# A change to a kernel

A Trainium2 kernel in raw Bass. Each change is traced through the code before it is run; then its result is given, and at the end why.

## The inputs

From the reference program:

~~~python
D_MODEL = 2048
BATCH = 1
SEQ = 256
DEPTH = 1
GRID_W = 64
CTX_LEN = 256
EPS = 1e-6
CONV_DIM = D_MODEL // 2
CONV_WIDTH = 31
SGU_DIM = D_MODEL // 2
SGU_CHUNK = 128
SGU_GROUPS = SGU_DIM // 128
NA_HEAD_DIM = 64
NA_HEADS = (D_MODEL // 2) // NA_HEAD_DIM
NA_DIM = NA_HEADS * NA_HEAD_DIM
NA_KH = 8
NA_KW = 16
N_BRANCH = 3
D_FF = 4 * D_MODEL
Q_OFF = 2 * CONV_DIM + 2 * SGU_DIM
K_OFF = Q_OFF + NA_DIM
V_OFF = K_OFF + NA_DIM
G_OFF = V_OFF + NA_DIM
IN_DIM = G_OFF + N_BRANCH * D_MODEL
NEG_INF = -1e30
DEPTH_2 = 2
CHUNK = 64
N_META = 16
Q_BLOCK = 128
N_MIXERS = 2
RMS_EPS = 1e-6
DA_HEADS = 8
DA_HEAD_DIM = D_MODEL // (2 * DA_HEADS)
DA_V_DIM = 2 * DA_HEAD_DIM
ROPE_THETA = 500000.0
ROPE_DIM = DA_HEAD_DIM // 4
POOL_WINDOWS = (2, 4, 8, 16)
POOL_GROUPS = len(POOL_WINDOWS)
POOL_GROUP_DIM = D_MODEL // POOL_GROUPS
N_ATTN_LAYERS = (DEPTH_2 + 1) // 2
N_POOL_LAYERS = DEPTH_2 // 2
_drawn_inputs = setup_inputs
def setup_inputs(seed=0):
    out = dict(first_inputs(seed))
    for name, value in second_inputs(seed + 1).items():
        if name != "x":
            out[name + "_2"] = value
    return out
def setup_inputs(seed=0):
    import zlib
    import numpy as np
    out = dict(_drawn_inputs(seed))
    spreads = {}
    factors = {'norm1_g': 2.981,
     'b_in': 7.701,
     'conv_b': 27.21,
     'conv_ln_g': 14.56,
     'conv_ln_b': 64.0,
     'sgu_ln_g': 6.454,
     'sgu_ln_b': 25.197,
     'sgu_b': 3.323,
     'na_rpb': 6.906,
     'b_o': 27.452,
     'b_ff1': 19.225,
     'b_ff2': 26.368,
     'attn_lambda_q1_2': 8.0,
     'norm2_g': 3.82}
    for name, (base, spread) in spreads.items():
        noise = np.random.default_rng([zlib.crc32(name.encode()), seed]).standard_normal(out[name].shape)
        drawn = base * np.exp(spread * noise) if base else spread * noise
        out[name] = jnp.asarray(drawn.astype(out[name].dtype))
    for name, factor in factors.items():
        out[name] = (out[name] * factor).astype(out[name].dtype)
    return out
~~~

## The kernel

This version passes the check below. Parts that the changes do not touch are left out, as marked.

~~~python
from contextlib import ExitStack
import numpy as np
import concourse.bass as bass
from concourse import mybir
F32 = mybir.dt.float32
F32R = mybir.dt.float32r
ALU = mybir.AluOpType
ACT = mybir.ActivationFunctionType
AX = mybir.AxisListType
D = 2048
# ... lines 11 to 16 stand in the diff
AHEAD = 3
MOD0 = (0, 4, 1, 5, 2, 6, 3, 7)
WHOLE = (2, 5)
NEARLY, NLEAD = 48, 4
NSTART = 64 + NLEAD
FIRST = 64 - 8 * len(WHOLE) + NLEAD
# ... lines 23 to 25 left out
NEG = -1e30
VECS = [("c", 16), ("cc", 16), ("b_mod", 96), ("n1g", 16), ("n2g", 16), ("b_in", 104), ("conv_b", 8),
        ("cln_g", 8), ("cln_b", 8), ("conv_w", 248), ("sln_g", 8), ("sln_b", 8), ("b_o", 16),
        ("b_ff1", 64), ("b_ff2", 16), ("fin_g", 16), ("pre_g", 32), ("post_g", 32), ("sub_g", 2),
# ... lines 30 to 41 left out
MEAN = dict(x=0, ctx=1, sgv_m=2, sgv=3, cv_m=4, cv=5, n2=6, s1=7, s2=8, on=9, z=17, pin=18, z2=19)
CHUNKS = {L: (0, 128, L - 128), T: (NM, L - 128)}
MCOL = 288
LAST = (5, 10, 14, 16)
ROW = dict(x=0, ctx=1, sgv_m=2, sgv=3, cv_m=4, cv=5, s1=6, on=7, z=15, z2=16)
# ... lines 47 to 54 left out
class Count:
    def __init__(self, sem):
        self.sem, self.n = sem, 0
    def up(self):
        self.n += 1
        return self.sem, 1
# ... lines 61 to 77 left out
def unit_plan():
    plan = []
    def full(name, m, kh=2):
# ... lines 81 to 94 left out
    for m in list(range(40 + NLEAD, 56)) + list(range(32, 40)) + list(range(24, 32)):
        full("w_in", m)
    for m in range(8):
        full("w_in", m)
        full("w_in", 8 + m)
    for m in range(16, 24):
        full("w_in", m)
    for g0, name in ((72, "w_sgu"), (88, "w_na"), (56, "w_conv")):
        for m in range(16):
            full("w_in", g0 + m)
            full(name, m, 1)
    for m in range(16):
        full("w_o", m)
    for c in range(4):
        if c == 0:
            lead("w_ff1", 0)
        for m in range(4 if c == 0 else 0, 16):
            full("w_ff1", 16 * c + m)
# ... lines 113 to 126 left out
    for h in range(8):
        for m in (16 + 2 * h, 17 + 2 * h, 2 * h, 2 * h + 1, 32 + 2 * h, 33 + 2 * h, 48 + 2 * h, 49 + 2 * h):
            full("w_ain", m)
    lead("w_aout", 0)
    for m in range(4, 16):
        full("w_aout", m)
    lead("w_pin", 0)
    for m in range(4, 32):
        full("w_pin", m)
# ... lines 136 to 138 left out
    for m in range(4, 16):
        full("w_pout", m)
# ... lines 141 to 179 left out
def build(nc, ar, out_d):
    ctx = ExitStack()
    with ctx:
        def sem(name):
            return ctx.enter_context(nc.semaphore(name))
        def sb(name, shape, dt=F32, stack=ctx, side="left"):
            return stack.enter_context(nc.sbuf_tensor(name, shape, dt, side=side))
        vec = sb("vec", [128, NVEC])
        cst = sb("cst", [128, NCONST])
        modv = sb("modv", [128, 128])
        vt = sb("vt", [128, 256])
        H = sb("H", [128, 16, L])
        over = ExitStack()
        extra, under, upon = [], [], []
# ... lines 194 to 202 stand in the diff
        his = [sb(f"hi{i}", [128, KU, 128], F32R) for i in range(NSPLIT)]
        los = [sb(f"lo{i}", [128, KU, 128], F32R) for i in range(NSPLIT)]
        tmp = [sb(f"tmp{i}", [128, L]) for i in range(7)]
        sqr = [sb(f"sqr{i}", [128, L]) for i in range(2)]
        ssum = sb("ssum", [128, L])
# ... lines 208 to 214 stand in the diff
            extra.append(sb(f"raw{NRAW + 2 + i}", [128, KU * 128], F32, first, "right"))
            upon.append(sb(f"upon{i}", [128, 12, T], F32, first, "right"))
        first.close()
        CH, CL = (sb(n, [128, 16, T], F32R, early, "right") for n in ("CH", "CL"))
        mrow = [sb(f"mrow{i}", [4, 512], F32, first, "right") for i in range(2)]
        CS = sb("CS", [128, 192], F32R, first, "right")
        comb = sb("comb", [128, 2], F32, first, "right")
        first.close()
        vf = [sb(f"vf{i}", [128, 512], F32, early, "right") for i in range(2)]
        phase = ExitStack()
        VTok = sb("VTok", [128, 4, 1024], F32, phase)
        extra.append(sb(f"raw{NRAW + 4}", [128, KU * 128], F32, first))
        first.close()
        raws += extra
        early.close()
# ... lines 230 to 236 stand in the diff
        brs = ExitStack()
        BH, BL = (sb(n, [128, 8, T], F32R, brs) for n in ("BH", "BL"))
        tg = [sb(f"tg{i}", [128, T], F32, brs) for i in range(3)]
# ... lines 240 to 246 stand in the diff
        SW = sb("SW", [32, 4, L], F32, late)
        VF = [sb(f"VF{i}", [128, 2, L], F32, late) for i in range(2)]
# ... lines 249 to 256 stand in the diff
        last.close()
        def dense(t):
            return t[:, :, :].rearrange("p k t -> p (k t)")[:, 0:16 * T].rearrange("p (k t) -> p k t", t=T)
        A1H, A1L, Y1H, Y1L = (dense(t) for t in (AH, AL, YH, YL))
        ctxv = G16[:, :].rearrange("p (k t) -> p k t", k=16)
# ... lines 262 to 267 stand in the diff
        M = G16[:, :].rearrange("p (m t) -> p m t", m=16)
        QK = [G16[:, 4 * L * i:4 * L * i + 4 * L].rearrange("p (j t) -> p j t", j=4) for i in range(2)]
        VK = [G16[:, 2176 + 768 * i:2944 + 768 * i].rearrange("p (j c) -> p j c", j=3) for i in range(2)]
        AT = G16[:, 3712:4096]
        G2 = G16[:, :].rearrange("p (m t) -> p m t", m=16)
        psum = [ctx.enter_context(nc.psum_tensor(f"ps{i}", [128, 512], F32)) for i in range(8)]
# ... lines 274 to 278 left out
        def col(name, i):
            o = VOFF[name] + i
            return vec[:, o:o + 1]
# ... lines 282 to 285 left out
            return ap.rearrange("p (r c) -> p r c", r=4)
        def turned(ap):
            return by_row(ap)[:, :, ::-1]
        def sumv(total, n):
            return total[:, L - n:L] if n == T else total[:, 0:n]
        s_vec, s_cst, s_x, s_meta, s_ctx, s_ws, s_bs, s_out = (
            sem(f"s_{n}") for n in ("vec", "cst", "x", "meta", "ctx", "ws", "bs", "out"))
        s_raw = [sem(f"s_raw{i}") for i in range(NRAW + NEXTRA)]
        s_rpb = [sem(f"s_rpb{i}") for i in range(3)]
        s_dve, s_act = sem("s_dve_chain"), sem("s_act_chain")
        s_hi, s_lo, s_unit, s_mod, s_modt, s_modv = (
            sem(f"s_{n}") for n in ("hi", "lo", "unit", "mod", "modt", "modv"))
        s_sq, s_add, s_mean, s_root, s_row = (sem(f"s_{n}") for n in ("sq", "add", "mean", "root", "row"))
        s_rt, s_rb, s_ah = sem("rt"), sem("rb"), sem("ah")
        s_tanh, s_silu, s_lamp, s_lam, s_lame, s_setup = (
            sem(f"s_{n}") for n in ("tanh", "silu", "lamp", "lam", "lame", "setup"))
        s_m0p, s_m0e, s_m0t, s_m0v, s_mx, s_hx, s_lx, s_cs, s_sqx = (
            sem(f"s_{n}") for n in ("m0p", "m0e", "m0t", "m0v", "mx", "hx", "lx", "cs", "sqx"))
        s_k, s_vf, s_vt, s_vtok, s_q, s_mask, s_qk, s_bias, s_max, s_exp, s_pn, s_ptr, s_pta, s_ptv, s_av, s_na = (
            sem(f"s_{n}") for n in ("k", "vf", "vt", "vtok", "q", "mask", "qk", "bias", "max", "exp", "pn", "ptr",
                                    "pta", "ptv", "av", "na"))
        s_ge, s_gm, s_gt, s_gd, s_sgv, s_xc, s_xn, s_vn = (
            sem(f"s_{n}") for n in ("ge", "gm", "gt", "gd", "sgv", "xc", "xn", "vn"))
        s_ga, s_gb, s_u, s_cv, s_cn, s_ct, s_cy = (sem(f"s_{n}") for n in ("ga", "gb", "u", "cv", "cn", "ct", "cy"))
        s_vnt, s_vq, s_sp, s_sy, s_sx, s_bh, s_bl = (sem(f"s_{n}") for n in ("vnt", "vq", "sp", "sy", "sx", "bh", "bl"))
        s_gate, s_br, s_madd, s_mix, s_yh, s_yl, s_wo, s_h, s_al, s_sh, s_shl = (
            sem(f"s_{n}") for n in ("gate", "br", "madd", "mix", "yh", "yl", "wo", "h", "al", "sh", "shl"))
        s_f1, s_fr, s_fh, s_fl, s_f2, s_fx, s_m1, s_m2, s_m3, s_m4, s_m5, s_l1, s_fin = (
            sem(f"s_{n}") for n in ("f1", "fr", "fh", "fl", "f2", "fx", "m1", "m2", "m3", "m4", "m5", "l1", "fin"))
        s_cp, s_si, s_st, s_sd, s_rope, s_vkt, s_vk, s_dq, s_dm, s_de, s_aa, s_att, s_at, s_amt, s_am = (
            sem(f"s_{n}") for n in ("cp", "si", "st", "sd", "rope", "vkt", "vk", "dq", "dm", "de", "aa", "att", "at",
                                    "amt", "am"))
        s_o, s_on, s_oy, s_ow, s_z, s_p1, s_px, s_ph, s_grp, s_gx, s_gh = (
            sem(f"s_{n}") for n in ("o", "on", "oy", "ow", "z", "p1", "px", "ph", "grp", "gx", "gh"))
# ... lines 320 to 324 left out
        raw_at, load_no, before, loads, last = [], [], [], [0] * (NRAW + NEXTRA), {}
# ... lines 326 to 355 left out
        block = ctx.enter_context(nc.Block())
        @block.sync
        def _(e):
            nxt = 0
            def block_in():
# ... lines 361 to 364 left out
                src = ar["w_mod"][m, h] if name in ("mod", "mod0", "mods") else ar[name][m, h]
                if before[nxt] is not None:
                    e.wait_ge(*raw_free[before[nxt]])
                e.dma_start(raws[raw_at[nxt]][:, :], src).then_inc(s_raw[raw_at[nxt]], 16)
                nxt += 1
            def bias_in(h):
                for half in range(2):
                    src = bass.AP(rel.tensor, rel.offset + (h * 15 + 5 - half) * 128, [[1, 64], [128, 6], [1, 64]])
                    e.dma_start(Bt[h % 3][64 * half:64 * half + 64, :, :], src).then_inc(s_rpb[h % 3], 16)
            unit = FIRST - 1
            def units(n):
                nonlocal unit
                for _ in range(n):
                    unit += 1
                    for _ in dve_at[unit]:
                        block_in()
            e.dma_start(vec[:, :], ar["vec"]).then_inc(s_vec, 16)
# ... lines 382 to 385 left out
            e.dma_start(H[:, :, NM:L], ar["x"]).then_inc(s_x, 16)
            for _ in range(4):
                block_in()
            e.dma_start(ctxv, ar["ctx"]).then_inc(s_ctx, 16)
            for _ in range(NSTART + NRAW + len(dve_at[FIRST - 1]) - 8):
                block_in()
            units(32 - NLEAD)
            e.dma_start(H[:, :, 0:NM], ar["meta"]).then_inc(s_meta, 16)
            e.wait_ge(s_vtok, 8)
            for h in range(3):
                bias_in(h)
            for n in range(38):
                units(1)
                u = n - 3
                if 0 <= u < 32 and u % 2 and 1 <= u // 2 < 14:
                    h = u // 2 + 2
                    e.wait_ge(s_bias, 2 * (h - 3) + 2)
                    bias_in(h)
            units(26)
            e.wait_ge(s_na, 16)
            e.dma_start(WS, ar["sgu_w"]).then_inc(s_ws, 16)
            e.dma_start(BSr, ar["sgu_b"].partition_broadcast(128)).then_inc(s_bs, 16)
            units(len(place_of) - unit - 1)
            for n, (k0, k1) in enumerate(zip((0, *LAST), LAST)):
                e.wait_ge(s_fin, n + 1)
# ... lines 411 to 413 left out
        def _(e):
# ... lines 415 to 520 left out
            lat = lambda k: [(A1H[:, k, :], A1L[:, k, :], slice(0, T))]
            both = lambda k: [(A1H[:, k, :], A1L[:, k, :], slice(0, T)), (CH[:, k, :], CL[:, k, :], slice(T, 2 * T))]
            def norms():
                for c, key in enumerate(("x", "ctx")):
# ... lines 525 to 587 left out
            def mod_turn(nb):
# ... lines 589 to 591 left out
                for j in range(4):
                    mm = e.matmul(XB[:, j:j + 1], macc[nb % 2][:, 128 * j:128 * j + 128], one, start=True, stop=True)
# ... lines 594 to 615 left out
            def attend(u):
                h, qt = u // 2, u % 2
                m, rs = h // 2, slice(64 * (h % 2), 64 * (h % 2) + 64)
# ... lines 619 to 623 left out
                e.matmul(s.ap[:, :], Q[rs, m, 128 * qt:128 * qt + 128], KA[rs, m, :], start=True,
# ... lines 625 to 633 left out
                tb.free = (s_ptv, h + 1) if qt else (s_pta, h + 1)
                yield
                if not qt:
# ... lines 637 to 641 left out
                for j in range(4):
                    mm = e.matmul(XB[rs, 0:T], VTok[:, j, 64 * h:64 * h + 64], PT[h % 2][:, j, :], start=(j == 0),
# ... lines 644 to 709 left out
            br = lambda k: [(BH[:, k, :], BL[:, k, :], slice(0, T))]
# ... lines 711 to 719 left out
            mixed = lambda k: [(Y1H[:, k, :], Y1L[:, k, :], slice(0, T))]
            for m in range(16):
                gemm(mixed, (s_wo, m + 1), ready=(lambda k: e.wait_ge(s_yl, k + 1)) if m == 0 else None)
            shifted = lambda k: [(AH[:, k, 0:T + 2], AL[:, k, 0:T + 2], slice(0, T + 2))]
            def h_ready(k):
                e.wait_ge(s_al, k + 1)
# ... lines 726 to 739 left out
                    gemm(mixed, sent(m))
            def last_norm():
                for _ in range(3):
                    yield
                mean("s1", 2048, T, last=ADD["s"] + 31)
# ... lines 745 to 751 stand in the diff
                e.wait_ge(s_al, 16 + k + 1)
                e.wait_ge(s_m5, 1)
            def diff_head(h):
                qk, vk, vfh = QK[h % 2], VK[h % 2], VF[h % 2]
                yield
# ... lines 757 to 781 left out
                for dst, src in ((0, A1[:, 16:144]), (128, A2[:, 16:144]), (256, A2[:, 144:L])):
                    mm = e.transpose(TB[:, dst:dst + 128], src, ident)
# ... lines 784 to 786 left out
                for c0, n, src in ((0, 16, A0), (16, 128, A1[:, 0:16]), (144, 128, A2[:, 0:16])):
                    mm = e.matmul(XB[0:16, c0:c0 + n], src, ident[0:n, 0:n], start=True, stop=True)
# ... lines 789 to 791 left out
                for d, b in ((0, s0), (1, s1)):
                    ds = slice(128 * d, 128 * d + 128)
                    opened(b)
                    e.wait_ge(s_am, h + 1)
                    e.matmul(b.ap[:, 0:L], vk[0:16, 0, ds], AM[:, :], start=True, stop=False, skip_group_check=True)
                    e.matmul(b.ap[:, NM:L], vk[:, 1, ds], AT[:, 0:T], start=False, stop=False, skip_group_check=True)
# ... lines 798 to 811 left out
            hr = spawn(head_runner())
            for h in range(8):
                for i in range(8):
                    gemm(full, (s_cp, 6 * h + i + 1) if i < 6 else (s_si, 2 * h + i - 5),
                         ready=a_ready if h == i == 0 else None)
# ... lines 817 to 823 stand in the diff
                while k >= 14 and hr in ticks.active:
                    tick()
                e.wait_ge(s_ow, k + 1)
            gemm_lead(yfull, lambda m: (s_z, m + 1), y_ready, joint=(0, 3))
            for m in range(4, 16):
                gemm(yfull, (s_z, m + 1))
# ... lines 830 to 837 left out
            gemm_lead(full, lambda m: (s_p1, m + 1), lambda k: e.wait_ge(s_al, 32 + k + 1), joint=(3, 3))
            for m in range(4, 16):
                gemm(full, (s_p1, m + 1))
            tail = lambda k: [(AH[:, k, NM:L], AL[:, k, NM:L], slice(0, T))]
            for m in range(16):
                gemm(tail, (s_si, 16 + m + 1))
            for g in range(4):
                for mp in range(2):
# ... lines 846 to 849 left out
                    for mi in range(2):
                        b = opened(bank[tile_at % 4])
                        tile_at += 1
                        for k in range(4):
                            kt = 4 * g + k
                            if mp == mi == 0:
                                e.wait_ge(s_al, 48 + kt + 1)
# ... lines 857 to 864 left out
            gemm_lead(lat, lambda m: (s_z, 16 + m + 1), lambda k: e.wait_ge(s_al, 64 + k + 1))
# ... lines 866 to 871 left out
        def _(e):
# ... lines 873 to 876 left out
            def first_part(i):
# ... lines 878 to 881 left out
                e.activation(his[u % NSPLIT][:, :, :], raws[raw_at[i]][:, :].rearrange("p (k m) -> p k m", k=KU),
                             ACT.Copy).then_inc(s_hi, 1)
# ... lines 884 to 893 left out
            def square(src, n, scale=1.0):
# ... lines 895 to 897 left out
                e.activation(sqr[n_sq % 2][:, 0:n], src, ACT.Square, scale=scale).then_inc(s_sq, 1)
# ... lines 899 to 917 left out
            def norms():
                e.wait_ge(s_cst, 16)
                for key, src, s_in in (("x", H[:, :, NM:L], s_x), ("ctx", ctxv, s_ctx)):
                    e.wait_ge(s_in, 16)
                    for j in range(4):
                        at = MEAN[key] * 4 + j
                        e.activation(squares[at], src[:, 4 * j:4 * j + 4, :], ACT.Square).then_inc(s_sqx, 1)
                        yield
                for key in ("x", "ctx"):
# ... lines 927 to 929 left out
                have.add("ctx")
            def mod0_out(r, nb):
# ... lines 932 to 936 left out
                e.activation(mrow[r % 2][:, :], SS[r % 2][0:4, :], ACT.Copy).then_inc(s_m0e, 1)
# ... lines 938 to 941 left out
            def modulate():
                n = 0
                for g in range(4):
                    while g not in have or 4 + g not in have or "ctx" not in have:
                        yield
                    yield
                    for k in range(4 * g, 4 * g + 4):
                        for hi in (A1H, CH):
                            e.wait_ge(s_mx, n + 1)
                            e.activation(hi[:, k, 0:T], tmp[n % 7][:, 0:T], ACT.Copy).then_inc(s_hx, 1)
# ... lines 952 to 965 left out
            def k_out(m):
# ... lines 967 to 969 left out
                e.activation(KA[:, m, :], acc[m % 4][:, :], ACT.Identity, bias=col("b_in", 40 + m)).then_inc(s_k, 1)
                yield
            def v_out(m):
# ... lines 973 to 977 left out
                e.activation(vf[m % 2][:, :], acc[m % 4][:, :], ACT.Identity,
                             bias=col("b_in", 48 + m)).then_inc(s_vf, 1)
# ... lines 980 to 984 left out
            def attend(u):
                h, qt = u // 2, u % 2
# ... lines 987 to 994 left out
                if not qt:
# ... lines 996 to 998 left out
                    e.activation(PT[h % 2][:, :, 0:128], TB[:, :].rearrange("p (j c) -> p j c", j=4),
                                 ACT.Copy).then_inc(s_pta, 1)
# ... lines 1001 to 1007 left out
            def q_out(m):
# ... lines 1009 to 1012 left out
                e.activation(turned(Q[:, m, :]), by_row(acc[m % 4][:, 0:T]), ACT.Identity, scale=0.125,
                             bias=vt[:, BQ + m:BQ + m + 1]).then_inc(s_q, 1)
                yield
            def gelu(g, done, t, bias):
# ... lines 1017 to 1024 left out
                e.activation(x[:, 0:T], acc[t % 4][:, 0:T], ACT.Identity, bias=bias)
# ... lines 1026 to 1036 left out
            for m in range(8):
                units(2)
                spawn(gelu(m, used["w_in", 24 + m, 0], m, col("b_in", 24 + m)))
# ... lines 1040 to 1042 left out
            def layer_norm(first, second, more=0):
                nonlocal n_root
                src = {"sgv": SGV, "cv": CV}[second]
# ... lines 1046 to 1050 left out
                e.activation(mean[:, 0:T], XB[:, 0:T], ACT.Copy).then_inc(s_root, 1)
# ... lines 1052 to 1054 left out
                for m in range(8):
                    e.wait_ge(s_xc, base + m + 1)
                    square(src[:, m, :], T)
# ... lines 1058 to 1063 left out
            def sgv_norm():
                yield from layer_norm("sgv_m", "sgv", 3)
                for m in range(8):
                    e.wait_ge(s_xn, m + 1)
                    e.activation(SGV[:, m, :], SGV[:, m, :], ACT.Identity, scale=col("sln_g", m),
                                 bias=col("sln_b", m)).then_inc(s_vn, 1)
# ... lines 1070 to 1072 left out
            def glu_out(m):
# ... lines 1074 to 1077 left out
                e.activation(x[:, 0:T], acc[2 * m % 4][:, 0:T], ACT.Identity, bias=col("b_in", m)).then_inc(s_ga, 1)
# ... lines 1079 to 1083 left out
            def conv_norm():
# ... lines 1085 to 1087 left out
                for m in range(8):
                    y, z = tmp[3 + m % 2], tmp[5 + m % 2]
                    e.wait_ge(s_cn, m + 1)
                    e.activation(y[:, 0:T], y[:, 0:T], ACT.Identity, scale=col("cln_g", m),
                                 bias=col("cln_b", m)).then_inc(*own.up())
                    e.wait_ge(own.sem, own.n)
# ... lines 1094 to 1103 left out
            def sgu_out(m):
# ... lines 1105 to 1109 left out
                e.activation(VQ[m % 4], TB[:, 0:T].rearrange("p (c q) -> p c q", c=2), ACT.Copy).then_inc(s_vq, 1)
                yield from gelu(8 + m, used["w_in", 16 + m, 0], m, col("b_in", 16 + m))
                yield
                e.wait_ge(s_sx, m + 1)
                e.activation(BH[:, m, :], tmp[3 + (8 + m) % 3][:, 0:T], ACT.Copy, scale=0.5).then_inc(s_bh, 1)
# ... lines 1115 to 1129 left out
            def mixed_out(m):
# ... lines 1131 to 1134 left out
                e.activation(Y1H[:, m, :], tmp[m % 3][:, 0:T], ACT.Copy, scale=0.5).then_inc(s_yh, 1)
                yield
            for n in range(3):
                if n == 2:
                    finish(cv)
                    e.wait_ge(s_unit, used["w_na", 15, 0])
                    for k in range(8):
                        e.wait_ge(s_cy, k + 1)
                        e.activation(BH[:, k, :], CV[:, k, :], ACT.Copy, scale=0.5).then_inc(s_bh, 1)
# ... lines 1144 to 1151 left out
            def wo_out(m):
# ... lines 1153 to 1157 left out
                e.activation(tmp[m % 3][:, 0:T], acc[m % 4][:, 0:T], ACT.Identity, bias=col("b_o", m)).then_inc(s_wo, 1)
# ... lines 1159 to 1163 left out
                e.activation(AH[:, m, 0:T], H[:, m, NM:L], ACT.Identity, scale=vt[:, G2M + m:G2M + m + 1])
                square(H[:, m, NM:L], T)
# ... lines 1166 to 1169 left out
            e.activation(AH[:, :, T:T + 2], shift, ACT.Copy).then_inc(s_shl, 1)
# ... lines 1171 to 1178 left out
            def ff1_out(c, m):
# ... lines 1180 to 1186 left out
                e.wait_ge(own.sem, own.n)
                if m == 0:
                    e.wait_ge(s_unit, used["w_ff2", 15, c - 1] if c else used["w_o", 15, 0])
                e.activation(Y1H[:, m, :], x[:, 0:T], ACT.Copy).then_inc(s_fh, 1)
                yield
            def ff2_out(m):
# ... lines 1193 to 1196 left out
                e.activation(x[:, 0:T], acc[m % 4][:, 0:T], ACT.Identity, bias=col("b_ff2", m)).then_inc(s_fx, 1)
# ... lines 1198 to 1203 left out
                e.activation(AH[:, m, NM:L], H[:, m, NM:L], ACT.Identity, scale=vt[:, FP + m:FP + m + 1])
                square(H[:, m, NM:L], T)
                square(H[:, m, NM:L], T, col("fin_g", m))
                yield
            def meta_tokens():
                mv, qv = (a[:, 0:T].rearrange("p (k t) -> p k t", k=16) for a in (tmp[6], macc[1]))
                e.wait_ge(s_meta, 16)
                e.wait_ge(s_modt, 16)
                e.activation(qv, H[:, :, 0:NM], ACT.Square).then_inc(s_m2, 1)
# ... lines 1213 to 1215 left out
                e.activation(AH[:, :, 0:NM], mv, ACT.Copy).then_inc(s_m4, 1)
# ... lines 1217 to 1248 left out
            def diff_head(h):
# ... lines 1250 to 1254 left out
                e.activation(vk[:, 1:3, :], TB[:, :].rearrange("p (j c) -> p j c", j=2), ACT.Copy)
                e.activation(vk[0:16, 0, :], XB[0:16, 0:256], ACT.Copy).then_inc(s_vk, 1)
# ... lines 1257 to 1271 left out
                e.activation(AT, TB[:, 0:384], ACT.Copy).then_inc(s_at, 1)
                e.wait_ge(s_amt, h + 1)
                e.activation(AM[:, :], XB[0:16, 0:L], ACT.Copy).then_inc(s_am, 1)
                yield
                for d in range(2):
# ... lines 1277 to 1279 left out
                    e.activation(ON[:, d, :], SS[d][:, 0:L], ACT.Copy).then_inc(s_on, 1)
                    e.wait_ge(s_on, 2 * h + d + 1)
                    square(ON[:, d, :], L)
                yield
                root(rows[(ROW["on"] + h) % 2], L, (s_cn, 8) if h == 0 else (s_row, 3) if h == 1 else (s_oy, 2 * h - 2))
                yield
                for d in range(2):
# ... lines 1287 to 1293 stand in the diff
                while n_root < (MEAN["s2"] if i < 16 else MEAN["pin"]) + 1:
                    yield
                yield
                e.wait_ge(s_si, i + 1)
                e.activation(x[:, 0:L if i < 16 else T], y[:, 0:L if i < 16 else T], ACT.Tanh,
                             scale=0.5).then_inc(s_st, 1)
# ... lines 1300 to 1317 left out
            def z_out(i, m, n, done):
# ... lines 1319 to 1324 left out
                e.activation(Z[:, m, 0:n], acc[m % 4][:, 0:n], ACT.Identity,
                             scale=col("post_g", i)).then_inc(s_z, 1)
# ... lines 1327 to 1336 left out
            turned_root(L)
            unit_at += 1
            first_parts(unit_at)
            def onto():
                for k in range(16):
# ... lines 1342 to 1348 stand in the diff
                        yield
                yield
                root(rown, L)
            spawn(onto())
            def pool_out(m):
# ... lines 1354 to 1359 left out
                e.activation(Y1H[:, m, :], tmp[2 + m % 2][:, NM:L], ACT.Copy).then_inc(s_ph, 1)
                yield
            def grp_out(m):
# ... lines 1363 to 1366 left out
                e.activation(A1H[:, m, :], tmp[(4 + m) % 7][:, 0:T], ACT.Copy).then_inc(s_gh, 1)
# ... lines 1368 to 1394 left out
        def _(e):
# ... lines 1396 to 1399 left out
            def done():
                e.wait_ge(own.sem, own.n)
# ... lines 1402 to 1407 left out
            def second_part(i):
                u = number_at[i]
                e.wait_ge(s_hi, u + 1)
                e.tensor_tensor(los[u % NSPLIT][:, :, :], raws[raw_at[i]][:, :].rearrange("p (k m) -> p k m", k=KU),
                                his[u % NSPLIT][:, :, :].bitcast(F32), ALU.subtract).then_inc(s_lo, 1)
            def second_parts(j):
                nonlocal n_mod
                for i in dve_at[j]:
                    name, nb, q = plan[i]
                    raw = raws[raw_at[i]]
                    if name == "mod":
                        m = macc[nb % 2]
# ... lines 1420 to 1460 left out
            e.tensor_tensor(cs[:, :, 2:4], sc, cs[:, :, 0:2].bitcast(F32), ALU.subtract).then_inc(s_cs, 1)
# ... lines 1462 to 1465 left out
            e.tensor_tensor(vt[:, LAMC:LAMC + 1], vt[:, LAMC + 2:LAMC + 3], vt[:, LAMC + 3:LAMC + 4],
                            ALU.subtract).then_inc(*own.up())
# ... lines 1468 to 1470 left out
            e.tensor_tensor(vt[:, FP:FP + 16], cols("fin_g", 16), cols("pre_g", 16), ALU.mult)
# ... lines 1472 to 1475 left out
            def norms():
                for key, src, dst in (("x", H[:, :, NM:L], XS), ("ctx", ctxv, ctxv)):
# ... lines 1478 to 1484 left out
                    for k in range(16):
                        if k == 0:
                            e.wait_ge(own.sem, row_made)
                        i = e.tensor_tensor(dst[:, k, :], src[:, k, :], r[:, 0:T], ALU.mult)
# ... lines 1489 to 1503 left out
            def modulate():
                n = n_low = 0
                def low(k):
                    nonlocal n_low
                    for hi, lo in ((A1H, A1L), (CH, CL)):
                        e.wait_ge(s_hx, n_low + 1)
                        e.tensor_tensor(lo[:, k, 0:T], tmp[n_low % 7][:, 0:T], hi[:, k, 0:T].bitcast(F32),
                                        ALU.subtract).then_inc(s_lx, 1)
                        n_low += 1
                for g in range(4):
                    while g not in have or 4 + g not in have or "ctx" not in have:
# ... lines 1515 to 1523 left out
                    for k in range(4 * g, 4 * g + 4):
                        for v, (src, o, at) in enumerate(((XS, G1, 0), (ctxv, G1C, 96))):
                            if n + v > 6:
                                e.wait_ge(s_lx, n + v - 6)
                            e.tensor_scalar(tmp[(n + v) % 7][:, 0:T], src[:, k, :], vt[:, o + k:o + k + 1],
# ... lines 1529 to 1556 left out
                    spawn(v_out(m - 8))
            finish(*ticks.active)
            def attend(u):
                h, qt = u // 2, u % 2
                s, sc, rs = SS[u % 2], st4[u % 6], slice(64 * (h % 2), 64 * (h % 2) + 64)
                loc = by_row(s[:, 0:T])
                e.wait_ge(s_mask, h + 1)
                e.wait_ge(s_qk, u + 1)
                e.tensor_tensor(loc, loc, Bt[h % 3][:, 2 - 2 * qt:6 - 2 * qt, :], ALU.add).then_inc(s_bias, 1)
                e.wait_ge(s_bias, u + 1)
                e.reduce_max(sc[:, 0:1], s[:, :], AX.X, negate=True).then_inc(s_max, 1)
                yield
                e.wait_ge(s_exp, u + 1)
                e.reciprocal(sc[:, 2:3], sc[:, 1:2]).then_inc(*own.up())
                done()
                e.tensor_scalar(Pt[u % 3][:, :], Pt[u % 3][:, :], sc[:, 2:3], None, ALU.mult).then_inc(s_pn, 1)
                yield
                if not qt:
# ... lines 1575 to 1578 left out
                e.tensor_copy(PT[h % 2][:, :, 128:256], TB[:, :].rearrange("p (j c) -> p j c", j=4)).then_inc(s_ptv, 1)
# ... lines 1580 to 1614 left out
            def layer_norm(first, second, more=0):
                src = {"sgv": SGV, "cv": CV}[second]
# ... lines 1617 to 1620 left out
                for m in range(8):
                    e.tensor_tensor(src[:, m, :], src[:, m, :], mean[:, 0:T], ALU.subtract).then_inc(s_xc, 1)
# ... lines 1623 to 1650 left out
            def convolve():
                t = n = 0
                for m in range(8):
                    while m not in glued:
                        yield
                    for w in range(31):
# ... lines 1657 to 1659 left out
                        s = col("conv_w", 8 * w + m)
                        if w == 0:
                            e.wait_ge(s_u, m + 1)
                            o = e.tensor_scalar(CV[:, m, :], U[:, m, 0:T], s, col("conv_b", m), ALU.mult, ALU.add)
# ... lines 1664 to 1691 left out
            def sgu_out(m):
# ... lines 1693 to 1706 left out
                e.scalar_tensor_tensor(out=BL[:, m, :], in0=y[:, 0:T], scalar=0.5, in1=BH[:, m, :].bitcast(F32),
                                       op0=ALU.mult, op1=ALU.subtract).then_inc(s_bl, 1)
# ... lines 1709 to 1713 left out
            def branch_out(n, m, name):
# ... lines 1715 to 1733 left out
                e.wait_ge(s_yh, m + 1)
                e.scalar_tensor_tensor(out=Y1L[:, m, :], in0=x[:, 0:T], scalar=0.5, in1=Y1H[:, m, :].bitcast(F32),
                                       op0=ALU.mult, op1=ALU.subtract).then_inc(s_yl, 1)
            for n, name in enumerate(("w_sgu", "w_na", "w_conv")):
                if n == 1:
                    e.wait_ge(s_unit, used["w_sgu", 15, 0])
                    for k in range(8):
                        e.tensor_copy(BH[:, k, :], NA[:, k, :]).then_inc(*own.up())
                        done()
                        e.tensor_tensor(BL[:, k, :], NA[:, k, :], BH[:, k, :].bitcast(F32),
                                        ALU.subtract).then_inc(s_bl, 1)
                if n == 2:
                    finish(cv)
                    e.wait_ge(s_unit, used["w_na", 15, 0])
                    for k in range(8):
                        e.wait_ge(s_bh, 8 + k + 1)
                        e.scalar_tensor_tensor(out=BL[:, k, :], in0=CV[:, k, :], scalar=0.5,
                                               in1=BH[:, k, :].bitcast(F32), op0=ALU.mult,
                                               op1=ALU.subtract).then_inc(s_bl, 1)
# ... lines 1753 to 1757 left out
            def wo_out(m):
# ... lines 1759 to 1761 left out
                e.scalar_tensor_tensor(out=H[:, m, NM:L], in0=tmp[m % 3][:, 0:T], scalar=modv[:, 32 + m:33 + m],
                                       in1=H[:, m, NM:L], op0=ALU.mult, op1=ALU.add).then_inc(s_h, 1)
                yield
                e.wait_ge(s_sq, SQ["n2"] + m + 1)
                e.scalar_tensor_tensor(out=AL[:, m, 0:T], in0=H[:, m, NM:L], scalar=vt[:, G2M + m:G2M + m + 1],
                                       in1=AH[:, m, 0:T].bitcast(F32), op0=ALU.mult,
                                       op1=ALU.subtract).then_inc(s_al, 1)
# ... lines 1769 to 1774 left out
            e.tensor_tensor(AL[:, :, T:T + 2], shift, AH[:, :, T:T + 2].bitcast(F32), ALU.subtract).then_inc(s_sh, 1)
# ... lines 1776 to 1786 left out
            def ff1_out(c, m):
# ... lines 1788 to 1795 left out
                e.tensor_tensor(sc[:, 0:1], b[:, T:T + 1], col("b_ff1", i), ALU.add).then_inc(s_f1, 1)
# ... lines 1797 to 1802 left out
                e.tensor_tensor(Y1L[:, m, :], x[:, 0:T], Y1H[:, m, :].bitcast(F32), ALU.subtract).then_inc(s_fl, 1)
            def ff2_out(c, m):
# ... lines 1805 to 1811 left out
                if c == 0:
                    e.wait_ge(s_al, m + 1)
                else:
                    e.wait_ge(s_f2, 16 * (c - 1) + m + 1)
                e.scalar_tensor_tensor(out=H[:, m, NM:L], in0=(tmp[m % 3] if c == 3 else b)[:, 0:T], scalar=g,
                                       in1=H[:, m, NM:L], op0=ALU.mult,
# ... lines 1818 to 1823 left out
                e.scalar_tensor_tensor(out=AL[:, m, NM:L], in0=H[:, m, NM:L], scalar=vt[:, FP + m:FP + m + 1],
                                       in1=AH[:, m, NM:L].bitcast(F32), op0=ALU.mult,
                                       op1=ALU.subtract).then_inc(s_al, 1)
            def meta_tokens():
                mv, qv = (a[:, 0:T].rearrange("p (k t) -> p k t", k=16) for a in (tmp[6], macc[1]))
                e.wait_ge(s_meta, 16)
                e.tensor_tensor(mv, H[:, :, 0:NM], cols("pre_g", 16).unsqueeze(2).broadcast_to([128, 16, NM]),
# ... lines 1831 to 1833 left out
                e.reduce_sum(ssum2[:, 0:NM], qv.rearrange("p k t -> p t k"), AX.X).then_inc(s_m3, 1)
                yield
                e.wait_ge(s_m4, 1)
                e.tensor_tensor(AL[:, :, 0:NM], mv, AH[:, :, 0:NM].bitcast(F32), ALU.subtract).then_inc(s_m5, 1)
# ... lines 1838 to 1849 left out
            def last_norm():
# ... lines 1851 to 1857 left out
                e.tensor_tensor(y[:, NM:L], XB[:, NM:L], s1[:, 0:T], ALU.mult).then_inc(*own.up())
                done()
                e.tensor_tensor(y[:, NM:L], y[:, NM:L], s1[:, 0:T], ALU.mult)
                e.tensor_copy(y[:, 0:NM], XB[:, 0:NM]).then_inc(s_l1, 1)
# ... lines 1862 to 1865 left out
                e.tensor_tensor(rown[:, NM:L], rown[:, NM:L], s1[:, 0:T], ALU.mult).then_inc(*own.up())
# ... lines 1867 to 1869 left out
                for k in range(16):
                    e.wait_ge(s_al, 16 + k + 1)
                    i = e.scalar_tensor_tensor(out=H[:, k, NM:L], in0=H[:, k, NM:L], scalar=col("fin_g", k),
# ... lines 1873 to 1879 left out
            def diff_head(h):
# ... lines 1881 to 1894 left out
                for i, (nq, nk) in enumerate(((128, L), (128, 144), (16, 16))):
# ... lines 1896 to 1919 left out
                    e.scalar_tensor_tensor(out=AA[0:nq, at:at + nk], in0=ee[0:nq, 0, 0:nk], scalar=sc[0:nq, 2:3],
                                           in1=ee[0:nq, 1, 0:nk], op0=ALU.mult, op1=ALU.subtract).then_inc(s_aa, 1)
# ... lines 1922 to 1930 left out
                for d in range(2):
                    e.wait_ge(own.sem, row_made)
                    e.tensor_tensor(ON[:, d, :], ON[:, d, :], r[:, 0:L], ALU.mult).then_inc(*own.up())
                    done()
                    e.wait_ge(s_sd, 2 * h + d + 1)
# ... lines 1936 to 1942 stand in the diff
                m = (16, 17, 0, 1, 32, 33)[i] + 2 * h
                dst = QK[h % 2][:, (2, 3, 0, 1)[i], :] if i < 4 else VF[h % 2][:, i - 4, :]
                while "ain" not in have:
                    yield
                e.wait_ge(s_unit, used["w_ain", m, 0])
# ... lines 1948 to 1953 left out
            def silu(i, t, done_at, n, c0, dst, key):
# ... lines 1955 to 1958 left out
                if i == 16:
                    e.wait_ge(s_al, 64)
# ... lines 1961 to 1992 left out
            units(27)
            finish(*ticks.active)
            scaled_at = []
            def scaled(k):
                e.tensor_tensor(Z[:, k, :], Z[:, k, :], XB[:, 0:L], ALU.mult).then_inc(*own.up())
# ... lines 1998 to 2005 stand in the diff
                    e.wait_ge(s_mean, MEAN["pin"])
                    e.tensor_copy(ssum[:, :], sqr[k % 2][:, :]).then_inc(s_add, 1)
                else:
                    e.wait_ge(s_add, ADD["pin"] + k)
                    e.tensor_tensor(ssum[:, :], ssum[:, :], sqr[k % 2][:, :], ALU.add).then_inc(s_add, 1)
            def onto():
                scaled(0)
                for k in range(16):
                    if 0 < k < 15:
                        scaled(k + 1)
                    e.wait_ge(own.sem, scaled_at[k])
                    e.tensor_tensor(H[:, k, :], Z[:, k, :], H[:, k, :], ALU.add).then_inc(s_h, 1)
# ... lines 2018 to 2038 left out
            def pool_out(m):
# ... lines 2040 to 2043 left out
                if m > 1:
                    e.wait_ge(s_al, 48 + m - 1)
# ... lines 2046 to 2048 left out
                src, w = u0, 1
                for i in range(m // 4 + 1):
                    dst, lo = (u1, x)[i % 2], 2 * w - 1
                    e.tensor_tensor(dst[:, lo:L], src[:, lo:L], src[:, lo - w:L - w], ALU.add).then_inc(*own.up())
                    done()
                    src, w = dst, 2 * w
                e.scalar_tensor_tensor(out=x[:, NM:L], in0=src[:, NM:L], scalar=1.0 / w, in1=u0[:, NM:L],
                                       op0=ALU.mult, op1=ALU.subtract).then_inc(s_px, 1)
                yield
                e.wait_ge(s_ph, m + 1)
                e.tensor_tensor(Y1L[:, m, :], x[:, NM:L], Y1H[:, m, :].bitcast(F32), ALU.subtract).then_inc(s_al, 1)
            def grp_out(m):
# ... lines 2061 to 2067 left out
                if m > 6:
                    e.wait_ge(s_al, 64 + m - 6)
# ... lines 2070 to 2074 left out
                e.tensor_tensor(A1L[:, m, :], x[:, 0:T], A1H[:, m, :].bitcast(F32), ALU.subtract).then_inc(s_al, 1)
# ... lines 2076 to 2081 left out
            for m in range(16):
                units(2)
                spawn(silu(16 + m, m, used["w_pin", 16 + m, 0], T, NM, G2[:, m, :], "pin"))
# ... lines 2085 to 2098 left out
            for k0, k1, k2 in zip((0, *LAST), LAST, (*LAST[1:], None)):
                then = scaled_group(k1, k2) if k2 else None
                e.wait_ge(own.sem, made)
                e.tensor_tensor(Z[:, k0:k1, 0:T], Z[:, k0:k1, 0:T], H[:, k0:k1, NM:L], ALU.add).then_inc(s_fin, 1)
                made = then
        @block.gpsimd
        def _(e):
# ... lines 2106 to 2108 left out
            def add(first, src, n, total=ssum):
                nonlocal n_add
                dst = sumv(total, n)
                if first is not None:
                    e.wait_ge(s_mean, first)
                    e.tensor_copy(dst, src).then_inc(s_add, 1)
                else:
                    e.wait_ge(s_add, n_add)
                    e.tensor_tensor(dst, dst, src, ALU.add).then_inc(s_add, 1)
# ... lines 2118 to 2121 left out
                add(first, sqr[n_sq % 2][:, 0:n], n, total)
                n_sq += 1
            def norm(key, count, n):
                for k in range(count):
                    add_square(None if k else MEAN[key], n)
            mask = cst[:, C_MASK:C_MASK + 64].unsqueeze(1).broadcast_to([128, 6, 64])
            e.wait_ge(s_cst, 16)
            for h in range(16):
                e.wait_ge(s_rpb[h % 3], 32 * (h // 3 + 1))
                e.tensor_tensor(Bt[h % 3][:, :, :], Bt[h % 3][:, :, :], mask, ALU.add).then_inc(s_mask, 1)
            for m in range(8):
                e.wait_ge(s_sgv, m + 1)
                add(None if m else MEAN["sgv_m"], SGV[:, m, :], T)
            norm("sgv", 8, T)
            def conv_sums():
                for _ in range(CONV_TICKS):
                    yield
                for m in range(8):
# ... lines 2140 to 2177 left out
def _constants():
# ... lines 2179 to 2183 left out
    mask = np.where((off >= 0) & (off < 16), 0.0, NEG).astype(np.float32)
    c[:, C_MASK:C_MASK + 64] = np.concatenate([mask[::-1], mask[::-1]], 0)
# ... lines 2186 to 2193 left out
def laid_out(inputs):
    a = {k: np.asarray(v) for k, v in inputs.items()}
    parts = {
# ... lines 2197 to 2199 left out
        "b_ff1": a["b_ff1"], "b_ff2": a["b_ff2"], "fin_g": a["final_g"], "pre_g": a["pre_norm_g_2"],
# ... lines 2201 to 2207 left out
    arrays = {
# ... lines 2209 to 2211 left out
        "ctx": _tokens(a["ctx"][0]),
# ... lines 2213 to 2220 left out
    for name, src in (("w_in", "w_in"), ("w_sgu", "w_sgu_out"), ("w_na", "w_na_out"), ("w_conv", "w_conv_out"),
                      ("w_o", "w_o"), ("w_ff1", "w_ff1"), ("w_ff2", "w_ff2"), ("w_ain", "attn_w_in_2"),
                      ("w_aout", "attn_w_out_2"), ("w_pin", "pool_w_in_2"), ("w_pout", "pool_w_out_2")):
        arrays[name] = _units(a[src][0])
# ... lines 2225 to 2239 left out
~~~

## The check

Each version is built for the chip and then run in the instruction-level simulator with its race detector on. The run must end, and the outputs must be finite and agree with the reference within bounds. A version can fail by a data race, a semaphore race, a deadlock, NaN or inf, wrong values, a read of memory that it has not written, or a refusal by the build. The simulator fills memory that was never written with NaN and refuses most reads of bytes that still belong to an earlier tile. The race detector takes semaphore waits and drains, with what follows from them, as order. Queue order serves between TensorE's matmuls and transposes, except in the row-tile case below; on another engine it does not order a compute instruction's write after an earlier compute instruction's read, whatever the distance. It also counts as data races, when nothing orders them, two engines on one PSUM bank and 32-partition quadrant, reads included; two matmuls from different row tiles of one tiling mode into one bank and quadrant; and two Pool instructions in which different Q7 cores both read or both write the same 16 partitions, the cores being counted from each operand's start partition. A wait on an engine's compute instruction covers its earlier compute instructions. Most reads of SBUF or PSUM bytes last written under another tensor's name are refused, padding included.

## Change 1, to the kernel above

~~~diff
--- before.py
+++ after.py
@@ -11,6 +11,7 @@
 T = 256
 NM = 16
 L = T + NM
+LP = 288
 KU = 8
 NRAW = 4
 NSPLIT = 5
@@ -194,9 +195,9 @@
         for i in range(2):
             under.append(sb(f"under{i}", [128, 12, T], F32, over))
             extra.append(sb(f"raw{NRAW + i}", [128, KU * 128], F32, over))
-            sb(f"beside{i}", [128, 16 * NM], F32, over)
+            sb(f"beside{i}", [128, 16 * (LP - T)], F32, over)
         over.close()
-        AH, AL = sb("AH", [128, 16, L], F32R), sb("AL", [128, 16, L], F32R)
+        AH, AL = sb("AH", [128, 16, LP], F32R), sb("AL", [128, 16, LP], F32R)
         pad = sb("pad", [128, 16])
         rt, spare = pad[:, 0:4], pad[:, 4:5]
         raws = [sb(f"raw{i}", [128, KU * 128]) for i in range(NRAW)]
@@ -208,7 +209,7 @@
         rows = [sb(f"row{i}", [128, L]) for i in range(2)]
         st4 = [sb(f"st{i}", [128, 4]) for i in range(6)]
         ones = {n: sb(f"ones{n}", [128, 128]) for n in (2048, 1024, 256)}
-        macc = [sb(f"macc{i}", [128, 512]) for i in range(2)]
+        maccs = sb("maccs", [128, 1024])
         G16 = sb("G16", [128, 16 * T])
         early, first = ExitStack(), ExitStack()
         for i in range(2):
@@ -230,7 +231,6 @@
         Q = sb("Q", [128, 8, T], F32, phase)
         Bt = [sb(f"Bt{i}", [128, 6, 64], F32, phase) for i in range(3)]
         Pt = [sb(f"Pt{i}", [128, 512], F32, phase) for i in range(3)]
-        PT = [sb(f"PT{i}", [128, 4, T], F32, phase) for i in range(2)]
         mid = ExitStack()
         NA, SGV = (sb(n, [128, 8, T], F32, mid, "right") for n in ("NA", "SGV"))
         phase.close()
@@ -240,7 +240,7 @@
         U = sb("U", [128, 8, T + 30], F32, mid, "right")
         CV = sb("CV", [128, 8, T], F32, mid, "right")
         mid.close()
-        YH, YL = (sb(n, [128, 16, L], F32R, ctx, "right") for n in ("YH", "YL"))
+        YH, YL = (sb(n, [128, 16, LP], F32R, ctx, "right") for n in ("YH", "YL"))
         brs.close()
         rown, ssum2 = sb("rown", [128, L]), sb("ssum2", [128, L])
         late = ExitStack()
@@ -249,8 +249,6 @@
         GS = [sb(f"GS{i}", [128, 2, L], F32, late) for i in range(2)]
         EE = [sb(f"EE{i}", [128, 2, L], F32, late) for i in range(2)]
         AA = sb("AA", [128, 432], F32, late)
-        AM = sb("AM", [16, L], F32, late)
-        ON = sb("ON", [128, 2, L], F32, late)
         late.close()
         last = ExitStack()
         Z = sb("Z", [128, 16, L], F32, last)
@@ -262,6 +260,10 @@
         squares = [two[j // 3][:, 4 * j % 12:4 * j % 12 + 4, :] for two in (under, upon) for j in range(4)]
         XS = VTok[:, :, :].rearrange("p a (b t) -> p (a b) t", t=T)
         KA = G16[:, :].rearrange("p (m t) -> p m t", m=8)
+        PT = [G16[:, 2048 + 1024 * i:3072 + 1024 * i].rearrange("p (j t) -> p j t", j=4) for i in range(2)]
+        macc = [maccs[:, 512 * i:512 * i + 512] for i in range(2)]
+        ON = maccs[:, 0:2 * L].rearrange("p (d t) -> p d t", d=2)
+        AM = maccs[0:16, 2 * L:3 * L]
         WS = G16[:, 0:1024].rearrange("p (g q) -> p g q", g=8)
         BSr = G16[:, 1024:2048].rearrange("p (g q) -> p g q", g=8)
         VQ = [G16[:, 2048 + 256 * i:2304 + 256 * i].rearrange("p (c q) -> p c q", c=2) for i in range(4)]
@@ -745,7 +747,7 @@
                 e.wait_ge(s_m3, 1)
                 mean("s2", 2048, L, ssum2, ADD["s"] + 32)
             spawn(last_norm())
-            full = lambda k: [(AH[:, k, :], AL[:, k, :], slice(0, L))]
+            full = lambda k: [(AH[:, k, 0:L], AL[:, k, 0:L], slice(0, L))]
             def a_ready(k):
                 for _ in range(max(0, k - 13)):
                     tick()
@@ -817,7 +819,7 @@
                     if i == 5:
                         tick()
                         heads.append(h)
-            yfull = lambda k: [(YH[:, k, :], YL[:, k, :], slice(0, L))]
+            yfull = lambda k: [(YH[:, k, 0:L], YL[:, k, 0:L], slice(0, L))]
             def y_ready(k):
                 if 8 <= k < 14 and hr in ticks.active:
                     tick()
@@ -1287,7 +1289,7 @@
                     e.wait_ge(s_oy, 2 * h + d + 1)
                     if h == d == 0:
                         e.wait_ge(s_unit, used["w_ff2", 15, 3])
-                    e.activation(YH[:, 2 * h + d, :], ON[:, d, :], ACT.Copy).then_inc(s_yh, 1)
+                    e.activation(YH[:, 2 * h + d, 0:L], ON[:, d, :], ACT.Copy).then_inc(s_yh, 1)
                 yield
             def silu(i):
                 x, y = tmp[i % 2], tmp[2 + i % 2]
@@ -1342,7 +1344,7 @@
                     e.wait_ge(s_h, 32 + k + 1)
                     if k == 0:
                         e.wait_ge(s_unit, used["w_aout", 15, 0])
-                    e.activation(AH[:, k, :], H[:, k, :], ACT.Identity,
+                    e.activation(AH[:, k, 0:L], H[:, k, :], ACT.Identity,
                                  scale=col("pre_g", 16 + k)).then_inc(s_ah, 1)
                     square(H[:, k, :], L)
                     if k % 2:
@@ -1936,7 +1938,7 @@
                     e.scalar_tensor_tensor(out=ON[:, d, :], in0=ON[:, d, :], scalar=vt[:, SG + d:SG + d + 1],
                                            in1=GS[h % 2][:, d, :], op0=ALU.mult, op1=ALU.mult).then_inc(s_oy, 1)
                     e.wait_ge(s_yh, 16 + 2 * h + d + 1)
-                    e.tensor_tensor(YL[:, 2 * h + d, :], ON[:, d, :], YH[:, 2 * h + d, :].bitcast(F32),
+                    e.tensor_tensor(YL[:, 2 * h + d, 0:L], ON[:, d, :], YH[:, 2 * h + d, 0:L].bitcast(F32),
                                     ALU.subtract).then_inc(s_ow, 1)
                 yield
             def copy_out(h, i):
@@ -1998,8 +2000,8 @@
                 scaled_at.append(own.n)
             def low(k):
                 e.wait_ge(s_ah, k + 1)
-                e.scalar_tensor_tensor(out=AL[:, k, :], in0=H[:, k, :], scalar=col("pre_g", 16 + k),
-                                       in1=AH[:, k, :].bitcast(F32), op0=ALU.mult, op1=ALU.subtract).then_inc(s_al, 1)
+                e.scalar_tensor_tensor(out=AL[:, k, 0:L], in0=H[:, k, :], scalar=col("pre_g", 16 + k),
+                                       in1=AH[:, k, 0:L].bitcast(F32), op0=ALU.mult, op1=ALU.subtract).then_inc(s_al, 1)
             def add(k):
                 e.wait_ge(s_sq, SQ["pin"] + k + 1)
                 if k == 0:
~~~

### Trace

1. The hunks in order.
 - `LP = 288` is a new row length.
 - `beside{i}` grows from 16·16 to 16·32 floats.
 - `AH`, `AL` become [128, 16, 288].
 - Two `macc` tensors become one `maccs` [128, 1024].
 - The two `PT` tensors leave `phase`.
 - `YH`, `YL` become [128, 16, 288].
 - `AM`, `ON` leave `late`.
 - New views: `PT[i]` over `G16` columns 2048+1024i to 3072+1024i, `macc[i]` over `maccs`, `ON` over `maccs` 0:544, `AM` over `maccs[0:16]` 544:816.
 - `full`, `yfull`, the `YH`, `AH`, `YL`, `AL` accesses are sliced to 0:L.
 - No semaphore, PSUM bank or wait changes.

2. Does the start region still match `AH` and `AL`? Per partition, `under` is 12·256·4 = 12288 bytes, `raw` 4096, and `beside` 16·32·4 = 2048. The sum is 18432, and one `AH` is 16·288·4 = 18432. The padding still matches, which closes the layout question.

3. Space. `AH`, `AL`, `YH` and `YL` each grow by 16·16·4 = 1024 bytes. `PT` frees 2·4·256·4 = 8192 bytes in `phase`; `ON` (2176) and `AM` (1088) are freed in `late`. The growth is small and the total cannot be formed from the printed lines.

4. Are the padding columns 272:288 read under the new shape? `dense` flattens and takes 0:4096, so `A1H[:, k, :]` is flat 256k to 256k+256, inside 4608, and the modulation and `gh` writes use the same view. `shifted` reads `AH[:, k, 0:T + 2]`, whose parts are written by `AH[:, m, 0:T]` and `AH[:, :, T:T + 2]`. `tail` reads NM:L. `full` and `yfull` now stop at L = 272, and their writers write 0:L or 0:NM plus NM:L. All 16 values of k have the same form; no read of columns 272:288 is printed. The new slices have unit inner step, so the operands stay legal.

5. Bounds of the `maccs` views. `macc[1]` is 512:1024. `ON` has 2·272 = 544 columns. `AM` takes 544:816 on partitions 0:16, so it starts at partition 0, like `vk[0:16, 0, ds]`, its matmul partner. `ON` and `AM` are disjoint. All bytes have one tensor name.

6. Does `ON` or `AM` meet live `macc` data? The last printed user of `macc[1]` is `qv` in `meta_tokens`: ACT writes it before `s_m2`, and DVE reads it in `reduce_sum(... qv ...).then_inc(s_m3, 1)`. PE waits `s_m3` for the mean and `e.wait_ge(s_m5, 1)` before the head gemms. DVE issues the `s_m5` instruction after the `qv` reduction, and the wait on it covers that earlier read. ACT writes `AM` after `e.wait_ge(s_amt, h + 1)`, a PE result of that head. `ON` comes later still, from `SS[d]`. This closes.

7. Next `PT`. How large is the `G16` view that holds the keys? `G16` has 16·256 = 4096 columns, and `KA = G16[:, :].rearrange("p (m t) -> p m t", m=8)`, so t = 512 and `KA[:, m, :]` is columns 512m to 512m+512. ACT writes all 512 in `e.activation(KA[:, m, :], acc[m % 4][:, :], ...)`. Thus `KA` fills `G16` entirely: m=4 is 2048:2560, m=5 is 2560:3072, m=6 is 3072:3584, m=7 is 3584:4096.
 `PT[0]` is 2048:3072, which is exactly `KA` m=4 and 5; `PT[1]` is 3072:4096, which is m=6 and 7.

8. Are keys 4 to 7 finished with before `PT` is written? PE `attend(u)` has `h, qt = u // 2, u % 2`, `m = h // 2`, and reads `KA[rs, m, :]`.
 - u=0: h=0, m=0. ACT writes `PT[0][:, :, 0:128]`: columns 2048:2176, 2304:2432, 2560:2688, 2816:2944.
 - u=1: DVE writes `PT[0][:, :, 128:256]`, the other halves. After head 0, all of `KA` m=4 and m=5 is lost.
 - u=2,3: head 1 writes `PT[1]`, so m=6 and m=7 are lost.
 - u=16: h=8, m=4. The score matmul reads `KA[0:64, 4, :]`, which holds head 6's probabilities transposed.
 - u=31: h=15, m=7 likewise.
 The printed `k_out` is the only writer of `KA`, and `s_vtok` and `s_q` gates do not rewrite it. Heads 8 to 15 therefore take scores against probabilities instead of keys. The values are finite, and half of `NA` is wrong. An order of heads other than u ascending does not help: each head overwrites two of the upper four key rows, and `e.wait_ge(s_bias, 2 * (h - 3) + 2)` and `s_mask, h + 1` both count heads upwards.

9. Is a read of `KA` also unordered with a write of `PT`? Take head 8, m=4. ACT writes `PT[0][:, :, 0:128]` for u=16 after PE's transposes; DVE writes 128:256 for u=17 likewise. Head 9 also has m=4, so QK of u=18 and 19 reads `KA[64:128, 4, :]`, the j=0 and j=1 rows of `PT[0]`.
 PE waits for the copies themselves at two places: `tb.free = (s_ptv, h + 1) if qt else (s_pta, h + 1)`, honoured at the next transposes into `TB`, and the wait ahead of the `VTok` matmuls. Right after setting `tb.free` the generator does `yield`, so the AV stage of a head does not follow its transposes directly. The pipeline runs one attend per unit, and scores for a later u are issued in such a gap.

10. Which u falls in the gap? Three `Pt` buffers and two `SS` banks point to a lag of two or three units; the yields in lines 625 to 633 are left out. With transposes(17) in flight, QK(19) fits lag 2. It waits for its `SS` bank, last read by exp(17), and exp(17) precedes the normalisation, transposes and the DVE copy of u=17. No order to that copy follows. With transposes(16), QK(18) at lag 2 waits exp(16), again before the ACT copy of u=16. At lag 3, QK(19) against u=16 waits exp(17), and whether ACT issued that after the copy depends on unseen lines.

11. Could something before QK order it? K rows needed only `s_k`, and Q rows only `s_q`; those concern ACT `k_out` and `q_out`. Before the change `KA` was read-only during attention, so no wait was there to hold a copy into `PT` until scores had read the keys, or the reverse. The Trainium skill ("Trainium Architecture — The Big Picture") says the engines run in parallel and are ordered only by semaphores. A PE read of `KA[4]` and a DVE or ACT write of the same `G16` bytes thus meet without a wait in the likely staggering.

12. Correction to any thought that the name rule stops it: `PT` and `KA` are both views of `G16`, so the refusal for another tensor's name does not arise. The copies write finite data, so NaN does not arise either. No new wait was added, so a deadlock has no source.

13. Weighing. Certain: `PT` destroys keys 4 to 7 before heads 8 to 15 read them, which would give wrong values at the end. Met earlier, while the run goes on: score matmuls of heads 8 and up read the `G16` bytes into which ACT or DVE copies transposed probabilities, with no semaphore between them in the probable stagger. The race detector would stop the run there before outputs are compared. The forecast is a data race on `G16`, with wrong values as the alternative if the hidden yields happen to order every pair.

Verdict before the run: it fails with a data race (chance of passing: 2 in 100).

### Result

The version failed with a data race.

~~~text
RaceCondition: Single-core race (core 0)
WRITE(G16) without proper synchronization with prior op READ(G16) which is PE instruction #2556, but this WRITE is only synchronized with PE instructions through #2555.
Prior Instruction I-5112 :  PE Matmult wait:S[s_exp]>=17 out=[dt.float32@ps4_set:[[512, 128], [1, 512]]] in=[dt.float32@G16_set+264192:[[4096, 64], [1, 512]], dt.float32@Q_set+132096:[[2048, 64], [1, 128]]] start_tensor_calc=True stop_tensor_calc=True tile_size=(64, 128) tile_position=(64, 0)  update:S[s_qk]++1
Current Instruction I-26983 : ACT Activation wait:S[s_av]>=7 out=[dt.float32@G16_set+2048:[[4096, 128], [256, 4], [1, 128]]] in=[dt.float32@ps6_set:[[512, 128], [1, 512]], 0, 1, 0] func=ActivationFunctionType.Copy  update:S[s_pta]++1
~~~

## Trying a fix

Steps 7 to 9 found it: the view `PT[0]` starts at `G16` column 2048, where `KA` row 4 lies. PE #2556 is head 9's score matmul (partition 64, the `G16` READ); the ACT WRITE waits `s_av` >= 7 and covers PE only through #2555. A repair needs a home for `PT` outside `KA`. One own buffer of 4096 bytes fits inside the 8192 freed; two would fill them, and with the 2048 that `AH` and `AL` add the left side in `phase` would exceed the old total.

~~~diff
--- before.py
+++ after.py
@@ -232,4 +232,5 @@
         Bt = [sb(f"Bt{i}", [128, 6, 64], F32, phase) for i in range(3)]
         Pt = [sb(f"Pt{i}", [128, 512], F32, phase) for i in range(3)]
+        PT = [sb("PT", [128, 4, T], F32, phase)] * 2
         mid = ExitStack()
         NA, SGV = (sb(n, [128, 8, T], F32, mid, "right") for n in ("NA", "SGV"))
@@ -261,5 +262,4 @@
         XS = VTok[:, :, :].rearrange("p a (b t) -> p (a b) t", t=T)
         KA = G16[:, :].rearrange("p (m t) -> p m t", m=8)
-        PT = [G16[:, 2048 + 1024 * i:3072 + 1024 * i].rearrange("p (j t) -> p j t", j=4) for i in range(2)]
         macc = [maccs[:, 512 * i:512 * i + 512] for i in range(2)]
         ON = maccs[:, 0:2 * L].rearrange("p (d t) -> p d t", d=2)
@@ -999,4 +999,6 @@
                     if h > 1:
                         e.wait_ge(s_av, h - 1)
+                    if h:
+                        e.wait_ge(s_av, h)
                     e.activation(PT[h % 2][:, :, 0:128], TB[:, :].rearrange("p (j c) -> p j c", j=4),
                                  ACT.Copy).then_inc(s_pta, 1)
@@ -1579,4 +1581,6 @@
                 if h > 1:
                     e.wait_ge(s_av, h - 1)
+                if h:
+                    e.wait_ge(s_av, h)
                 e.tensor_copy(PT[h % 2][:, :, 128:256], TB[:, :].rearrange("p (j c) -> p j c", j=4)).then_inc(s_ptv, 1)
                 yield
~~~

No copy touches the keys any more. The two buffers are now one, so both copies of head h wait `s_av` >= h, the end of head h-1's `VTok` matmuls. In `phase` the left side stands 2048 bytes below the passing kernel: `AH` and `AL` add 2048, `PT` gives back 4096. A deadlock would need those matmuls to wait, in unseen lines, for the copy they now hold back, which is unlikely. A fault in the `maccs` views could still have been hidden. Chance of passing: 82 in 100.

The patched version passed the check.

The run confirms that `PT` outside `G16` ends the race and that the waits neither deadlock nor leave a later fault; the patched version was not run on a chip. The patch cures the fault. It gives up the second `PT` buffer, so head h's copies wait for head h-1's `VTok` matmuls, and 4096 of the 8192 bytes freed in `phase`. That `s_av` counts one per head was a guess at left-out lines. The DVE wait was not tested alone.

## Why change 1 failed

A write after another engine's read needs an order that covers the read; the message reports a WRITE that lacks it, since its order with PE ends one instruction before the READ. Before the change `PT` had its own tensors and nothing wrote `KA` during attention, so no such wait was needed.

A chip would be harmed too. The code settles it: head 0 already overwrites keys that heads 8 to 11 need, whatever the timing, and the Trainium skill ("Trainium Architecture — The Big Picture") calls unsynchronised access to the same memory a real hazard.

The trace in hindsight. The forecast before the first run was right. Steps 7 and 8 decided it by matching `PT` to key rows 4 to 7 while those keys were still needed. Step 10 also named the likely pair: "QK(18) at lag 2 waits exp(16)" before the ACT copy of u=16, which fits `s_exp>=17`.

One false statement, in step 4: "no read of columns 272:288 is printed". `A1H[:, 1, :]` is flat 256:512 and so covers columns 272:288 of row 0. Those bytes are written through the same view first, so the conclusion stands.

Steps 9 and 10 rested on left-out yields; the result settles that the stagger leaves the pair unordered. The certain wrong values of step 8 were not run to a comparison. The patched version has neither fault.

To carry over. When a buffer is moved into a view of a shared tensor, lay its column range over every other view of that tensor, and find the last read of the old contents, and check that the first new write is ordered after it, before trusting the slot as free.
